# A change to a kernel

A Trainium2 kernel in Tile for eight cores. Each change is traced through the code before it is run; then its result is given, and at the end why.

## The inputs

From the reference program:

~~~python
D_MODEL = 1024
BATCH = 1
SEQ = 1024
DEPTH = 1
DEC_BATCH = 1
DEC_SEQ = 256
PAST_LEN = 128
GRID_W = 64
GDN_HEADS = 4
GDN_DK = 128
GDN_DV = 128
CONV_K = 5
CHUNK = 64
ATT_HEADS = 4
ATT_KV_HEADS = 2
ATT_HD = 128
ATT_GROUP = ATT_HEADS // ATT_KV_HEADS
Q_BLOCK = 128
ROPE_THETA = 10000.0
D_FF = 4 * D_MODEL
EPS = 1e-6
GDN_QK = GDN_HEADS * GDN_DK
GDN_VW = GDN_HEADS * GDN_DV
GDN_CONV_W = 2 * GDN_QK + GDN_VW
ATT_Q = ATT_HEADS * ATT_HD
ATT_KV = ATT_KV_HEADS * ATT_HD
MIX_WIDTH = GDN_VW + ATT_Q
IN_SIZES = (GDN_CONV_W, GDN_VW, GDN_HEADS, GDN_HEADS, GDN_HEADS, GDN_HEADS, ATT_Q, ATT_KV, ATT_KV)
IN_WIDTH = sum(IN_SIZES)
kernel_name = "hybrid_bidir_gdn_axial_gqa_encoder"
_drawn_inputs = setup_float32
def setup_float32(seed: int = 0) -> dict:
    key = jax.random.key(0)
    ks = jax.random.split(key, 20)
    f32 = jnp.float32
    def gain(k, shape):
        return 1.0 + 0.1 * jax.random.normal(k, shape, f32)
    dt = jnp.exp(jax.random.uniform(ks[6], (DEPTH, 2, GDN_HEADS), f32, math.log(0.001), math.log(0.1)))
    dt_bias = dt + jnp.log(-jnp.expm1(-dt))
    A_log = jnp.log(jax.random.uniform(ks[7], (DEPTH, 2, GDN_HEADS), f32, 1.0, 16.0))
    return {
        "x_prompt": jax.random.normal(ks[0], (BATCH, SEQ, D_MODEL), f32),
        "x_sample": jax.random.normal(ks[1], (DEC_BATCH, DEC_SEQ, D_MODEL), f32),
        "norm_mix_pre": gain(ks[2], (DEPTH, D_MODEL)),
        "w_in": jax.random.normal(ks[3], (DEPTH, D_MODEL, IN_WIDTH), f32) * D_MODEL ** -0.5,
        "conv_w": jax.random.normal(ks[4], (DEPTH, CONV_K, GDN_CONV_W), f32) * CONV_K ** -0.5,
        "A_log_f": A_log[:, 0],
        "A_log_b": A_log[:, 1],
        "dt_bias_f": dt_bias[:, 0],
        "dt_bias_b": dt_bias[:, 1],
        "gdn_norm_w": gain(ks[8], (DEPTH, GDN_DV)),
        "q_norm_w": gain(ks[9], (DEPTH, ATT_HD)),
        "k_norm_w": gain(ks[10], (DEPTH, ATT_HD)),
        "w_out": jax.random.normal(ks[11], (DEPTH, MIX_WIDTH, D_MODEL), f32) * MIX_WIDTH ** -0.5,
        "norm_mix_post": gain(ks[12], (DEPTH, D_MODEL)),
        "norm_mlp_pre": gain(ks[13], (DEPTH, D_MODEL)),
        "w_up": jax.random.normal(ks[14], (DEPTH, D_MODEL, D_FF), f32) * D_MODEL ** -0.5,
        "w_down": jax.random.normal(ks[15], (DEPTH, D_FF, D_MODEL), f32) * D_FF ** -0.5,
        "norm_mlp_post": gain(ks[16], (DEPTH, D_MODEL)),
    }
def setup_float32(seed=0):
    import zlib
    import numpy as np
    out = dict(_drawn_inputs(seed))
    spreads = {}
    factors = {'q_norm_w': 3.855, 'k_norm_w': 3.766}
    for name, (base, spread) in spreads.items():
        noise = np.random.default_rng([zlib.crc32(name.encode()), seed]).standard_normal(out[name].shape)
        drawn = base * np.exp(spread * noise) if base else spread * noise
        out[name] = __import__('jax').numpy.asarray(drawn.astype(out[name].dtype))
    for name, factor in factors.items():
        out[name] = (out[name] * factor).astype(out[name].dtype)
    return out
def setup_inputs():
    return {k: jnp.asarray(v).astype(jnp.bfloat16) for k, v in setup_float32(0).items()}
~~~

## The kernel

This version passes the check below. Parts that the changes do not touch are left out, as marked.

~~~python
import numpy as np
import ml_dtypes
from contextlib import ExitStack
from concourse import mybir, bass
import concourse.tile as tile
from concourse.libnrt import PhysicalAddress, get_dma_mask_from_physical, logical_to_physical_core_id
BF = mybir.dt.bfloat16
F32 = mybir.dt.float32
U16 = mybir.dt.uint16
AF = mybir.ActivationFunctionType
# ... lines 11 to 17 stand in the diff
    tgt = arm.logical - arm.logical % 8 + r
    phys = logical_to_physical_core_id(tgt, arm.node_id_4)
    pa = PhysicalAddress.from_phys(phys, node_id=arm.node_id_4)
    return dict(pid=pa.pnc, routing_id=pa.rid, dma_engine_mask=get_dma_mask_from_physical(arm.pa.phys, phys))
def incs_from(arm, r):
    src = logical_to_physical_core_id(arm.logical - arm.logical % 8 + r, arm.node_id_4)
    return bin(get_dma_mask_from_physical(src, arm.pa.phys)).count("1")
def make_tables():
    bf = ml_dtypes.bfloat16
    p = np.arange(128)
    ident = np.eye(128)
    negf = np.where(p[None, :] >= p[:, None], 0.0, -1e30)
    negr = np.where(p[None, :] <= p[:, None], 0.0, -1e30)
    uf = (p[:, None] <= p[None, :]).astype(np.float32)
    ur = (p[:, None] >= p[None, :]).astype(np.float32)
    cb = np.concatenate([ident, negf, negr, np.ones((128, 128)), uf, ur], 1).astype(bf)
    cf = np.concatenate([uf, ur, np.ones((128, 128), np.float32)], 1).astype(np.float32)
    pd = np.zeros((2, 128, 308), np.float32)
    for d in range(2):
        for j in range(128):
            pd[d, 127 - j if d else j, j] = 1
            n = 32 * (3 - j // 32) + j % 32
            pd[d, 127 - n if d else j, 128 + j] = 1
        for j in range(4):
            pd[d, (j ^ 1) if d else j, 256 + j] = 1
        for c in range(47):
# ... lines 44 to 46 left out
            pd[d, r, 260 + c] = 1
    pd = pd.astype(bf)
    msk = np.zeros((128, 2, 7, 64), np.uint16)
    for ty in range(2):
        for l in range(7):
            s = 1 << l
            cols = [c for c in range(128) if (c // s) % 2 == ty]
            for ci, c in enumerate(cols):
                for r in range(128):
# ... lines 56 to 62 stand in the diff
            tt = (1024 if i < 4 else 256) - 1 - n if d else n
            row = (tt // 64).astype(np.float32)[:, None] * inv[None, :]
# ... lines 65 to 72 stand in the diff
        for o, blk in enumerate([d, 2 + d, 1 - d, 3 - d]):
# ... lines 74 to 80 stand in the diff
        self.off, self.made = {}, {}
    def want(self, name, shape, dtype, p0, p1):
        n = int(np.prod(shape[1:])) * (4 if dtype == F32 else 2)
        self.spec.append((name, shape, dtype, p0, p1, (n + 31) // 32 * 32))
    def plan(self):
        placed = []
        for s in sorted(self.spec, key=lambda s: (-s[5], s[3])):
            busy = sorted((o, o + q[5]) for o, q in placed if not (q[4] < s[3] or s[4] < q[3]))
            at = 0
            for a, b in busy:
                if at + s[5] <= a:
                    break
                at = max(at, b)
            assert at + s[5] <= self.limit, (s[0], at, s[5])
            placed.append((at, s))
            self.off[s[0]] = at
        self.top = max(o + s[5] for o, s in placed)
        self.by = {s[0]: s for s in self.spec}
    def get(self, name):
        if name not in self.made:
            _, shape, dtype, _, _, _ = self.by[name]
            self.made[name] = self.pool.tile(list(shape), dtype, name=name, offset=self.off[name])
        return self.made[name]
def kernel(tc, ins, outs):
# ... lines 105 to 112 left out
    V, S, T, G = nc.vector, nc.scalar, nc.tensor, nc.gpsimd
    SYNC = mybir.DependencyInfo(mybir.DependencyClass.Sync, mybir.DependencyReason.DATA)
    NOSYNC = mybir.DependencyInfo(mybir.DependencyClass.NoSync, mybir.DependencyReason.DATA)
    def after(a, b, info=SYNC):
        tc.add_manual_dep(a.ins, b.ins.name, info, reason="order")
    with ExitStack() as ctx:
        ctx.enter_context(nc.allow_non_contiguous_dma(reason="column slices"))
        RP = ctx.enter_context(tc.sbuf_pool(name="rot", bufs=2))
        AP_ = ctx.enter_context(tc.sbuf_pool(name="arena", bufs=1))
        PF = ctx.enter_context(tc.psum_pool(name="pf", bufs=2))
        PR = ctx.enter_context(tc.psum_pool(name="pr", bufs=2))
        PA = ctx.enter_context(tc.psum_pool(name="pa", bufs=2))
        PB = ctx.enter_context(tc.psum_pool(name="pb", bufs=1))
        turn = [0]
        def ps(ty=None):
            if ty is None:
                ty = turn[0] = 1 - turn[0]
            if ty == 0:
                return PF.tile([128, 512], F32, name="psf", tag="psf")
# ... lines 132 to 138 stand in the diff
        W("wu3", [128, 8, 1024], BF, 4, 6)
        W("wo", [128, 8, 1024], BF, 2, 4)
        W("wd0", [128, 8, 1024], BF, 2, 7)
# ... lines 142 to 148 left out
        W("kv", [128, 2, 2, 640], BF, 0, 3)
# ... lines 150 to 154 left out
        W("osnd", [128, 5, 128], BF, 3, 4)
        W("orcv", [128, 5, 128], BF, 0, 4)
        W("cb", [128, 768], BF, 0, 8)
# ... lines 158 to 187 stand in the diff
                W(f"M{l}_{ty}", [128, 5, 128], BF, 0, 3)
            W(f"Xi_{ty}", [128, 5, 128], BF, 0, 3)
            W(f"VK_{ty}", [128, 5, 256], BF, 2, 3)
# ... lines 191 to 195 left out
            W(f"mt_{ty}", [128, 5, 128], BF, 3, 3)
            W(f"qp_{ty}", [128, 5, 128], BF, 3, 3)
        W("junk", [128, 1024], BF, 0, 0)
# ... lines 199 to 207 stand in the diff
            W(n, [128, 8, 160], BF, 4, 5 if n == "mixw" else 7)
        W("hm", [128, 8, 160], BF, 4, 6)
        W("act", [128, 32, 160], BF, 5, 7)
        W("x1t0", [112, 1024], BF, 5, 8)
# ... lines 212 to 218 stand in the diff
            W(n, [128, w], F32, a, b)
        for ty in range(2):
            W(f"gh_{ty}", [128, 10], BF, 2, 3)
# ... lines 222 to 228 stand in the diff
        kvh = nc.s_assert_within(pid >> 2, 0, 1, skip_runtime_bounds_check_because="pid is below 8")
        dd = pid & 1
        cat = [g_("cat0"), g_("cat1")]
        snd = [g_("snd0"), g_("snd1")]
        land, kv, X0, X1 = g_("land"), g_("kv"), g_("X0"), g_("X1")
        G0, Gp, G1, orcv = g_("G0"), g_("Gp"), g_("G1"), g_("orcv")
        x5 = [land[:, 1024 * i:1024 * i + 1024] for i in range(5)]
        hT = land[:, 5120:5120 + 5184].rearrange("p (k t) -> p k t", k=8)
# ... lines 237 to 242 left out
        pl0 = S.preload_act_table_set("silu_and_others")
        with tc.collective(replica_groups=[list(range(8))],
                           shared_outs=[cat[0][:], cat[1][:], land[:], kv[:], X1[:], G1[:], orcv[:]],
                           sems=7) as cc:
            s_att, s_gdn, s_o, s_c1, s_c0, s_f0, s_f1 = cc.sems
            cb, cf, pd, msk = g_("cb"), g_("cf"), g_("pd"), g_("msk")
            ident = cb[:, 0:128]
            neg = [cb[:, 128:256], cb[:, 256:384]]
            ones_b = cb[:, 384:512]
            ub = [cb[:, 512:640], cb[:, 640:768]]
            uu = [cf[:, 0:128], cf[:, 128:256]]
            ones_f = cf[:, 256:384]
            pdir = pd[:, 0:128]
            pdb = pd[:, 128:256]
            mskv = msk[:].bitcast(U16).rearrange("p (a l s) -> p a l s", a=2, l=7)
            sp = ins["x_prompt"][0]
            ss = ins["x_sample"][0]
            dma = nc.sync.dma_start
            wv = g_("wv")
            xh = g_("xh")
            for i in range(4):
                dma(out=x5[i], in_=sp[bass.ds(dd * (896 - 256 * i) + 128 * i, 128), :])
                if i == 0:
                    dma(out=pd[:], in_=d_pd[bass.ds(dd, 1)].squeeze(0))
                    dma(out=wv[0:15, :], in_=ins["conv_w"][0].rearrange("j (g x) -> (j g) x", g=3)[:, bass.ds(hh * 128, 128)])
            dma(out=x5[4], in_=ss[bass.ds(dd * 128, 128), :])
            dma(out=xh[0:2, :], in_=sp[bass.ds(512 - dd * 2, 2), :])
            dma(out=xh[2:4, :], in_=ss[bass.ds(128 - dd * 2, 2), :])
            for j, n in ((3, "norm_mix_pre"), (0, "norm_mix_post"), (1, "norm_mlp_pre"), (2, "norm_mlp_post")):
# ... lines 272 to 278 stand in the diff
            for j, n in enumerate(["A_log_f", "A_log_b", "dt_bias_f", "dt_bias_b"]):
                dma(out=aux[:, 4 * j:4 * j + 4], in_=ins[n][0:1, :].partition_broadcast(128))
            dma(out=wz[:, :, 0:128], in_=wi[:, :, bass.ds(hh * 128 + 1536, 128)])
# ... lines 282 to 290 stand in the diff
            dma(out=msk[:].bitcast(U16), in_=d_msk[:])
            xa, xb = g_("xa"), g_("xb")
            dma(out=xa[:], in_=sp[bass.ds(dd * 512 + hh * 128, 128), :])
            dma(out=xb[:], in_=ss[bass.ds(dd * 128 + hh * 32, 32), :])
# ... lines 295 to 298 left out
            for n in range(2):
                for q in range(2):
                    dma(out=wu[n][:, :, 512 * q:512 * q + 512], in_=wuv[:, :, 1024 * n + 512 * q:1024 * n + 512 * q + 512])
            wcol, diag = g_("wcol"), g_("diag")
            pw = pa()
            pwb = pw[:].bitcast(BF)
            T.transpose(pwb[:, 0:47], wv[:], pd[0:47, 260:307])
            V.tensor_copy(wcol[:], pwb[:, 0:47])
            nwb = wcol[:, 39:47].unsqueeze(2)
# ... lines 308 to 311 left out
            def stat(i):
                s_, n = stage(i)
                if i in (2, 5):
                    junk = g_("junkv")
                    V.scalar_tensor_tensor(junk[0:n, :], s_, 1.0 / 1024, s_, op0=ALU.mult, op1=ALU.mult, accum_out=sst[0:n, i:i + 1])
                else:
                    junk = g_("junk")
# ... lines 319 to 322 left out
            def diag_r(i):
                s_, n = stage(i)
                dr = drs[i] = RP.tile([128, 128], BF, name="dr", tag="dr", bufs=3)
                if i < 5:
                    V.tensor_scalar(dr[:], pdir, rst[:, i:i + 1], None, op0=ALU.mult)
                    pts[i] = []
                    for hf in range(2):
                        pt = ps()
# ... lines 331 to 333 left out
                else:
                    V.tensor_scalar(dr[0:4, 0:4], pd[0:4, 256:260], rst[0:4, i:i + 1], None, op0=ALU.mult)
                    pt = pts[i] = pa()
                    for k in range(8):
                        T.matmul(pt[:, 4 * k:4 * k + 4], lhsT=s_[:, 128 * k:128 * k + 128], rhs=dr[0:4, 0:4], start=True, stop=True)
            def evac(i, hf):
                if i == 5:
                    pv = pts[5][:, 0:32].rearrange("p (k t) -> p k t", k=8)
# ... lines 342 to 344 left out
                pt = pts[i][hf]
# ... lines 346 to 385 left out
            G.tensor_tensor(at3, aux[:].unsqueeze(1).to_broadcast([128, 4, 16]), oh[:, 1], op=ALU.mult)
            V.tensor_reduce(aux4[:], at3, axis=AX.X, op=ALU.add)
            after(V.tensor_tensor(diag[:], ident.unsqueeze(1).to_broadcast([128, 15, 128]),
                                  wcol[:, 0:15].unsqueeze(2).to_broadcast([128, 15, 128]), op=ALU.mult), ev, NOSYNC)
            zs, gates = g_("zs"), g_("gates")
            silus = []
            def base(i):
                return 2 + 128 * i if i < 4 else 518
            for i in range(5):
                pp = pa()
                for k in range(8):
                    T.matmul(pp[:, 0:128], lhsT=hT[:, k, base(i):base(i) + 128], rhs=wz[:, k, :], start=(k == 0), stop=(k == 7))
                silus.append(S.activation(zs[:, i, :], pp[:, 0:128], AF.Silu))
            pT = g_("pT")
            for half in range(2):
                for g in range(3):
                    pp = ps()
                    for k in range(8):
# ... lines 404 to 409 stand in the diff
                    T.matmul(pg_[:, 4 * i:4 * i + 4], lhsT=hT[:, k, base(i):base(i) + 128], rhs=gw[:, k, :], start=(k == 0), stop=(k == 7))
            V.tensor_copy(gates[:], pg_[:, 0:20])
            for i in range(5):
# ... lines 413 to 418 left out
                silus.append(S.activation(X0[:, i, :], pc[:, 0:384], AF.Silu))
            pl1 = S.preload_act_table_set("natural_log_exp_and_others")
# ... lines 421 to 423 left out
            def act(out, in_, func, **kw):
                a = S.activation(out, in_, func, **kw)
                after(a, pl1, NOSYNC)
                return a
# ... lines 428 to 433 stand in the diff
            eb, beta, u, na, gg, ea = v52("eb"), v52("beta"), v52("u"), v52("na"), v52("gg"), g_("ea")
            act(eb, gv[:, :, :, 0], AF.Exp, scale=-1.0)
            V.tensor_scalar(eb, eb, 1.0, None, op0=ALU.add)
            V.reciprocal(beta, eb)
            av = aux4[:].rearrange("p (d c) -> p d c", d=2)
            V.tensor_tensor(u, gv[:, :, :, 1], av[:, :, 1].unsqueeze(1).to_broadcast([128, 5, 2]), op=ALU.add)
            V.scalar_tensor_tensor(na, u, -1.0, u, op0=ALU.mult, op1=ALU.min)
            act(na, na, AF.Exp)
            act(na, na, AF.Ln, bias=1.0)
            V.scalar_tensor_tensor(u, u, 0.0, na, op0=ALU.max, op1=ALU.add)
            act(ea[:], av[:, :, 0], AF.Exp)
            V.scalar_tensor_tensor(gg, u, -1.0, ea[:].unsqueeze(1).to_broadcast([128, 5, 2]), op0=ALU.mult, op1=ALU.mult)
            for dst, o in ((G0, 0), (Gp, 1)):
                V.tensor_copy(dst[:, 0, :], beta[:, :, o])
                V.tensor_copy(dst[:, 1, :], gg[:, :, o])
            sq = g_("sq")
            sl = g_("sl")[:].rearrange("p (a b) -> p a b", a=5)
            for i in range(5):
                V.tensor_tensor(sq[:, i], X0[:, i, 0:256], X0[:, i, 0:256], op=ALU.mult)
                V.tensor_reduce(sl[:, i, :], sq[:, i].rearrange("p (b c) -> p b c", b=2), axis=AX.X, op=ALU.add)
# ... lines 454 to 462 left out
            for arm in tc.SwitchCoreId([mybir.EngineType.Pool]):
                me = arm.logical % 8
                cc.remote_dma(X1[:], X0[:], remote_sem=s_gdn, **peer_of(arm, me ^ 1))
                cc.remote_dma(G1[:], Gp[:], remote_sem=s_gdn, **peer_of(arm, me ^ 1))
                cc.wait_inc(s_gdn, 2 * incs_from(arm, me ^ 1), acquire=[X1[:], G1[:]])
# ... lines 468 to 470 left out
            def gdn_pre(ty):
                X, Gt = XS[ty], GS[ty]
                n = f"_{ty}"
                pg = ps(ty)
# ... lines 475 to 477 left out
                V.tensor_tensor(gq[:], Gt[:, 1, :], gh[:, 0, :], op=ALU.subtract)
                V.tensor_copy(gh[:, 1, :], gq[:])
                V.tensor_tensor(gq[:], gh[:, 0, :], gh[:, 1, :], op=ALU.add)
                T.matmul(pg[:, 0:5], lhsT=uu[ty], rhs=gq[:], start=True, stop=True)
                T.matmul(pg[:, 5:10], lhsT=ones_f, rhs=gq[:], start=True, stop=True)
# ... lines 483 to 489 stand in the diff
                act(ex[:, 2, :], dl[:], AF.Exp)
                V.tensor_scalar(nb[:, 0, :], Gt[:, 0, :], -1.0, None, op0=ALU.mult)
                V.tensor_tensor(nb[:, 1, :], nb[:, 0, :], ex[:, 0, :], op=ALU.mult)
                VK, KB, ke, qd, AQ = g_("VK" + n), g_("KB" + n), g_("ke" + n), g_("qd" + n), g_("AQ" + n)
# ... lines 494 to 500 stand in the diff
                        T.matmul(pe[:, 0:128], lhsT=gh[:, a, c:c + 1].to_broadcast([128, 128]), rhs=ub[ty], start=(a == 0), stop=False)
                    T.matmul(pe[:, 0:128], lhsT=ident, rhs=neg[ty], start=False, stop=True)
                    ET = RP.tile([128, 128], BF, name="ET", tag="ET", bufs=3)
                    act(ET[:], pe[:, 0:128], AF.Exp, bias=ngc[:, c:c + 1])
                    ptb = pe[:, 128:320].bitcast(BF)
                    T.transpose(ptb[:, 0:128], k_[:, c], ident)
                    T.transpose(ptb[:, 128:256], KB[:, c, :], ident)
                    T.transpose(ptb[:, 256:384], q_[:, c], ident)
                    TT = RP.tile([128, 384], BF, name="TT", tag="TT", bufs=3)
                    if c % 2:
                        S.copy(TT[:], ptb[:, 0:384])
                    else:
                        V.tensor_copy(TT[:], ptb[:, 0:384])
                    pq = ps(ty)
                    T.matmul(pq[:, 0:256], lhsT=TT[:, 0:128], rhs=TT[:, 128:384], start=True, stop=True)
# ... lines 516 to 522 stand in the diff
                ex = EX[ty]
                q_, k_, v_ = X[:, :, 0:128], X[:, :, 128:256], X[:, :, 256:384]
                def bc(a):
                    return a.unsqueeze(2).to_broadcast([128, 5, 128])
                G.tensor_tensor(VKs[ty][:, :, 0:128], v_, bc(Gt[:, 0, :]), op=ALU.mult)
                G.tensor_tensor(VKs[ty][:, :, 128:256], k_, bc(nb[:, 1, :]), op=ALU.mult)
                G.tensor_tensor(KE[ty][:], k_, bc(ex[:, 2, :]), op=ALU.mult)
                G.tensor_tensor(QD[ty][:], q_, bc(ex[:, 0, :]), op=ALU.mult)
            def inv_level(ty, l):
                s = 1 << l
                e, lt = ty, 1 - ty
                AQ, Xi, Ti, M = QK[ty], g_(f"Xi_{ty}"), g_(f"M0_{ty}"), g_(f"M{l}_{ty}")
                def cols(ap, w):
                    return ap.rearrange("p (n two s) -> p n two s", two=2, s=s)[:, :, w, :]
                def colsc(t, w):
                    return t[:].rearrange("p c (n two s) -> p (c n) two s", two=2, s=s)[:, :, w, :]
                pm = ps(ty)
                for c in range(5):
                    s_ = ident if l == 0 else Ti[:, c, :]
                    T.matmul(pm[:, 64 * c:64 * c + 64], lhsT=AQ[:, c, 0, :], rhs=cols(s_, e), start=True, stop=True)
                V.copy_predicated(colsc(M, e).rearrange("p (c n) s -> p c n s", c=5),
                                  mskv[:, ty, l, :].rearrange("p (n s) -> p n s", s=s).unsqueeze(1).to_broadcast([128, 5, 64 // s, s]),
                                  pm[:, 0:320].rearrange("p (c n s) -> p c n s", c=5, s=s))
                if 0 < l < 6:
                    pq = ps(ty)
                    for c in range(5):
                        T.matmul(pq[:, 64 * c:64 * c + 64], lhsT=Xi[:, c, :], rhs=cols(M[:, c, :], e), start=True, stop=True)
                    S.copy(colsc(Ti, e), pq[:, 0:320].rearrange("p (n s) -> p n s", s=s))
                px = ps(ty)
                for c in range(5):
                    T.matmul(px[:, 64 * c:64 * c + 64], lhsT=M[:, c, :], rhs=cols(Xi[:, c, :], lt), start=True, stop=True)
                S.copy(colsc(Xi, lt), px[:, 0:320].rearrange("p (n s) -> p n s", s=s))
            def gdn_post(ty):
                n = f"_{ty}"
                uw, mt, qp, Xi = g_("uw" + n), g_("mt" + n), g_("qp" + n), g_("Xi" + n)
                AQ, ke, qd, ex = QK[ty], KE[ty], QD[ty], EX[ty]
                for c in (range(5) if ty == 0 else (3, 2, 1, 4, 0)):
                    pu = ps(ty)
                    T.matmul(pu[:, 0:256], lhsT=Xi[:, c, :], rhs=VKs[ty][:, c, :], start=True, stop=True)
                    S.copy(uw[:, c, :], pu[:, 0:256])
                    pz = ps(ty)
                    T.matmul(pz[:, 0:128], lhsT=qd[:, c, :], rhs=ident, start=True, stop=False)
                    T.matmul(pz[:, 0:128], lhsT=uw[:, c, 128:256], rhs=AQ[:, c, 1, :], start=False, stop=True)
                    T.matmul(pz[:, 128:256], lhsT=uw[:, c, 128:256], rhs=ke[:, c, :], start=True, stop=True)
                    S.copy(qp[:, c, :], pz[:, 0:128])
                    V.scalar_tensor_tensor(mt[:, c, :], ident, ex[:, 1, c:c + 1], pz[:, 128:256], op0=ALU.mult, op1=ALU.add)
                UW[ty], MT[ty], QP[ty] = uw, mt, qp
            oown, osnd = g_("oown"), g_("osnd")
            def scan(seq, first):
                S_prev = None
                for ty, c in seq:
                    S_new = None
                    if (ty, c) != seq[-1]:
# ... lines 576 to 579 left out
                        S_new = RP.tile([128, 128], BF, name=f"S{first}", tag=f"S{first}", bufs=3)
                        V.tensor_copy(S_new[:], pn[:, 0:128])
                    po = ps(0)
                    T.matmul(po[:, 0:128], lhsT=QK[ty][:, c, 1, :], rhs=UW[ty][:, c, 0:128], start=True, stop=S_prev is None)
                    if S_prev is not None:
# ... lines 585 to 640 stand in the diff
            for q in range(2):
# ... lines 642 to 650 stand in the diff
                pb = PB.tile([128, 1024], F32, name="pb", tag="pb")
                if i < 4:
                    nk = 8
                    T.matmul(pb[:, 0:512], lhsT=qT[:, i, :], rhs=kv[:, 0, 0, 0:512], start=True, stop=True)
                    T.matmul(pb[:, 512:1024], lhsT=qT[:, i, :], rhs=kv[:, 1, 0, 0:512], start=True, stop=True)
                    vs = [kv[:, a, 1, 128 * t:128 * t + 128] for a in range(2) for t in range(4)]
                else:
                    nk = 2
                    T.matmul(pb[:, 0:128], lhsT=qT[:, i, :], rhs=kv[:, 0, 0, 512:640], start=True, stop=True)
                    T.matmul(pb[:, 128:256], lhsT=qT[:, i, :], rhs=kv[:, 1, 0, 512:640], start=True, stop=True)
                    vs = [kv[:, a, 1, 512:640] for a in range(2)]
# ... lines 662 to 671 stand in the diff
                    T.transpose(ptb[:, 128 * k:128 * k + 128], pr[:, 128 * k:128 * k + 128], ident)
                prT = RP.tile([128, 1024], BF, name="prT", tag="prT", bufs=1)
                V.tensor_copy(prT[:, 0:nn], ptb[:, 0:nn])
                po = pa()
                for k in range(nk):
                    T.matmul(po[:, 0:128], lhsT=prT[:, 128 * k:128 * k + 128], rhs=vs[k], start=(k == 0), stop=(k == nk - 1))
                V.reciprocal(sm[:], sm[:])
                oo = RP.tile([128, 128], BF, name="oo", tag="oo")
                V.tensor_scalar(oo[:], po[:, 0:128], sm[:], None, op0=ALU.mult)
                pf = pa()
# ... lines 682 to 689 left out
            def cat_exchange(kind, sem):
                for arm in tc.SwitchCoreId([mybir.EngineType.Pool]):
                    me = arm.logical % 8
                    d, h = me & 1, me >> 1
                    tot = 0
                    for k in range(1, 4):
                        t = (h + k) % 4
                        cc.remote_dma(cat[kind][:, h, :], snd[kind][:, slot(t, d), :], remote_sem=sem, **peer_of(arm, 2 * t + d))
                        tot += incs_from(arm, 2 * t + d)
                    G.tensor_copy(cat[kind][:, h, :], snd[kind][:, slot(h, d), :])
# ... lines 700 to 721 stand in the diff
                cc.wait_inc(s_o, incs_from(arm, me ^ 1), acquire=[orcv[:]])
            cat_exchange(1, s_c1)
            so, og = g_("so"), g_("og")
            V.tensor_tensor(oown[:], oown[:], orcv[:], op=ALU.add)
            for i in range(5):
                jk = RP.tile([128, 128], BF, name="junks", tag="junks")
                S.activation(jk[:], oown[:, i, :], AF.Square, accum_out=so[:, i:i + 1])
            rsqrt_act(so[:], so[:], 1.0 / 128)
            pt = pa()
            ptb = pt[:].bitcast(BF)
            for i in range(5):
                V.scalar_tensor_tensor(og[:, i, :], oown[:, i, :], so[:, i:i + 1], zs[:, i, :], op0=ALU.mult, op1=ALU.mult)
                ogt = T.transpose(ptb[:, 128 * i:128 * i + 128], og[:, i, :], pdir if i < 4 else pdb)
            V.tensor_copy(snd[0][:, :, 0:128], ptb[:, 0:512].rearrange("p (a b) -> p a b", a=4))
            V.tensor_copy(snd[0][:, :, 128:160], ptb[:, 512:640].rearrange("p (a b) -> p a b", a=4))
# ... lines 737 to 739 left out
            pbw = PB.tile([128, 1024], F32, name="pb", tag="pb")
# ... lines 741 to 749 left out
            pr = pa()
# ... lines 751 to 779 left out
            def up(g):
                pp = ps()
# ... lines 782 to 807 left out
            for b, (t0, nt) in enumerate(TB):
                pt = pa()
                ptb = pt[:].bitcast(BF)
# ... lines 811 to 818 left out
            for b, (t0, nt) in enumerate(TB):
                mg = [(0, 4), (4, 4)] if b == 0 else [(0, 4), (4, 4)]
                pss = pa()
                pt = pa()
                ptb = pt[:].bitcast(BF)
                for m0, nm in mg:
                    pp = ps()
# ... lines 826 to 841 left out
                for arm in tc.SwitchCoreId([mybir.EngineType.Pool]):
                    me = arm.logical % 8
                    sem = (s_f0, s_f1)[b]
                    if me == 0:
                        cc.wait_inc(sem, sum(incs_from(arm, s) for s in range(1, 8)), acquire=[land[:]])
                    else:
                        d, h = me & 1, me >> 1
                        if b == 0:
                            c0 = 1024 * (h + 4 * d)
                            dst = land[0:112, c0:c0 + 1024]
                        else:
                            dst = land[64 * d:64 * d + 48, 8192 + 1024 * h:9216 + 1024 * h]
                        cc.remote_dma(dst, fin[b], remote_sem=sem, **peer_of(arm, 0))
# ... lines 855 to 865 left out
~~~

## The check

Each version is built for the chip and then run in the instruction-level simulator with its race detector on. The run must end, and the outputs must be finite and agree with the reference within bounds. A version can fail by a data race, a semaphore race, a deadlock, NaN or inf, wrong values, a read of memory that it has not written, or a refusal by the build. The simulator fills memory that was never written with NaN and refuses most reads of bytes that still belong to an earlier tile. Tile gives a tile its slot at its first write; tiles of one tag take their slots in the order in which the code first writes them, while other ready work may be reordered; a deadlock over slots is found when the kernel is built. The race detector takes semaphore waits and drains, with what follows from them, as order. Queue order serves between TensorE's matmuls and transposes, except in the row-tile case below; on another engine it does not order a compute instruction's write after an earlier compute instruction's read, whatever the distance. It also counts as data races, when nothing orders them, two engines on one PSUM bank and 32-partition quadrant, reads included; two matmuls from different row tiles of one tiling mode into one bank and quadrant; and two Pool instructions in which different Q7 cores both read or both write the same 16 partitions, the cores being counted from each operand's start partition. A wait on an engine's compute instruction covers its earlier compute instructions. Most reads of SBUF or PSUM bytes last written under another tensor's name are refused, padding included.

## Change 1, to the kernel above

~~~diff
--- before.py
+++ after.py
@@ -11,7 +11,6 @@
 ALU = mybir.AluOpType
 AX = mybir.AxisListType
 EPS = 1e-6
-DBG = None
 def input_shard_spec():
     return {}
 def peer_of(arm, r):
@@ -56,7 +55,7 @@
                     if r // (2 * s) == c // (2 * s) and (r // s) % 2 != ty:
                         msk[r, ty, l, ci] = 1
     inv = 10000.0 ** (-np.arange(32, dtype=np.float32) / 32).astype(np.float32)
-    rope = np.zeros((2, 128, 5, 2, 2, 32), np.float32)
+    rope = np.zeros((2, 128, 5, 3, 2, 32), np.float32)
     for d in range(2):
         for i in range(5):
             n = (128 * i + p) if i < 4 else p
@@ -65,8 +64,10 @@
             col = (tt % 64).astype(np.float32)[:, None] * inv[None, :]
             rope[d, :, i, 0, 0] = np.cos(row)
             rope[d, :, i, 0, 1] = np.cos(col)
-            rope[d, :, i, 1, 0] = np.sin(row)
-            rope[d, :, i, 1, 1] = np.sin(col)
+            rope[d, :, i, 1, 0] = -np.sin(row)
+            rope[d, :, i, 1, 1] = -np.sin(col)
+            rope[d, :, i, 2, 0] = np.sin(row)
+            rope[d, :, i, 2, 1] = np.sin(col)
     oh = np.zeros((8, 2, 4, 16), np.float32)
     for c in range(8):
         d, h = c & 1, c >> 1
@@ -74,7 +75,7 @@
             oh[c, 0, o, 4 * blk + h] = 1
             oh[c, 1, o, 4 * blk + h] = 1
     oh = oh.reshape(8, 128).astype(bf)
-    return cb, cf, pd, msk.reshape(128, 896), rope.reshape(2, 128, 640), oh
+    return cb, cf, pd, msk.reshape(128, 896), rope.reshape(2, 128, 960), oh
 class Arena:
     def __init__(self, pool, limit):
         self.pool, self.limit, self.spec = pool, limit, []
@@ -132,7 +133,7 @@
             return PR.tile([128, 512], F32, name="psr", tag="psr")
         def pa():
             return PA.tile([128, 512], F32, name="psa", tag="psa")
-        A = Arena(AP_, 196000)
+        A = Arena(AP_, 199936)
         W = A.want
         for n in range(3):
             W(f"wu{n}", [128, 8, 1024], BF, 0, 5 if n < 1 else 6)
@@ -158,30 +159,35 @@
         W("cf", [128, 384], F32, 0, 3)
         W("pd", [128, 308], BF, 0, 4)
         W("msk", [128, 896], BF, 0, 3)
-        W("xa", [128, 1024], BF, 0, 3)
-        W("xb", [32, 1024], BF, 0, 3)
+        W("xa", [128, 1024], BF, 0, 1)
+        W("xb", [32, 1024], BF, 0, 1)
         W("wcol", [128, 47], F32, 0, 8)
         W("diag", [128, 15, 128], BF, 0, 1)
         W("rowb", [128, 3, 128], BF, 0, 1)
-        W("rstq", [128, 5, 2], F32, 1, 3)
+        W("rstq", [128, 5], F32, 1, 3)
+        W("rstk", [128, 5], F32, 1, 2)
         W("zs", [128, 5, 128], BF, 1, 4)
         W("qT", [128, 5, 128], BF, 1, 3)
         W("xh", [4, 1024], BF, 0, 0)
         W("wg", [128, 8, 3, 128], BF, 0, 1)
-        W("wt", [128, 8, 384], BF, 0, 1)
+        W("wtq", [128, 8, 128], BF, 0, 2)
+        W("wtk", [128, 8, 256], BF, 0, 1)
         W("wz", [128, 8, 128], BF, 0, 1)
         W("gw", [128, 8, 4], BF, 0, 1)
         W("wgt", [128, 8, 16], BF, 0, 1)
         W("pT", [128, 3, 648], BF, 1, 1)
-        W("rope", [128, 5, 2, 2, 32], F32, 0, 1)
-        W("ctab", [128, 5, 2, 2, 2, 32], F32, 0, 1)
-        W("stab", [128, 5, 2, 2, 2, 32], F32, 0, 1)
+        W("rope", [128, 5, 3, 2, 32], F32, 0, 1)
+        for qk in range(2):
+            W(f"ctab{qk}", [128, 5, 2, 2, 32], F32, 0, 2)
+            W(f"stab{qk}", [128, 5, 2, 2, 32], F32, 0, 2)
         W("oh", [128, 2, 4, 16], BF, 0, 1)
         W("aux", [128, 16], BF, 0, 1)
         W("wv", [47, 128], BF, 0, 0)
         W("gtmp", [128, 8, 4, 16], F32, 0, 0)
         W("sq", [128, 5, 256], BF, 1, 1)
-        W("qk16", [128, 5, 2, 128], BF, 1, 2)
+        W("q16", [128, 5, 128], BF, 1, 2)
+        W("k16", [128, 5, 128], BF, 1, 2)
+        W("t2", [128, 5, 128], F32, 1, 2)
         W("xk", [128, 5, 128], F32, 1, 2)
         for ty in range(2):
             for l in range(7):
@@ -199,9 +205,9 @@
         W("junkv", [128, 1024], BF, 0, 0)
         W("oown", [128, 5, 128], F32, 3, 4)
         W("og", [128, 5, 128], BF, 4, 4)
-        W("xT", [128, 8, 160], BF, 3, 5)
-        W("xw", [128, 8, 160], BF, 3, 4)
-        W("wpp", [128, 8], F32, 3, 4)
+        W("xT", [128, 8, 160], BF, 0, 5)
+        W("xw", [128, 8, 160], BF, 0, 4)
+        W("wpp", [128, 8], F32, 0, 4)
         W("mix2", [128, 8, 160], BF, 4, 5)
         W("r1b", [128, 160], BF, 4, 5)
         for n in ("sqm", "mixw", "x1"):
@@ -212,7 +218,7 @@
         W("x1t1", [48, 1024], BF, 5, 8)
         W("fw", [128, 8, 160], BF, 7, 8)
         small = [("tick", 1, 2, 2), ("epsc", 1, 0, 8), ("sst", 6, 0, 0), ("rst", 6, 0, 0), ("gws", 32, 0, 0), ("atmp", 64, 0, 0), ("aux4", 4, 0, 2),
-                 ("ssqk", 10, 1, 2), ("eb", 10, 1, 2), ("beta", 10, 1, 2), ("u", 10, 1, 2), ("na", 10, 1, 2), ("ea", 2, 1, 2),
+                 ("ssq", 5, 1, 2), ("ssk", 5, 1, 2), ("eb", 10, 1, 2), ("beta", 10, 1, 2), ("u", 10, 1, 2), ("na", 10, 1, 2), ("ea", 2, 1, 2),
                  ("gg", 10, 1, 2), ("sl", 10, 1, 2), ("so", 5, 3, 4), ("mhalf", 6, 0, 0), ("gates", 20, 1, 2),
                  ("r1", 160, 4, 4), ("sA", 2, 5, 8), ("r22", 2, 5, 8), ("sF0", 1, 7, 8), ("sF1", 1, 7, 8)]
         for n, w, a, b in small:
@@ -222,7 +228,6 @@
             for n, w in (("gq", 5), ("gc", 10), ("ngc", 5), ("ex", 15), ("dl", 5), ("nb", 10)):
                 W(f"{n}_{ty}", [128, w], F32, 2, 3)
         A.plan()
-        print("arena top", A.top)
         g_ = A.get
         pid = nc.sync.partition_id()
         hh = nc.s_assert_within(pid >> 1, 0, 3, skip_runtime_bounds_check_because="pid is below 8")
@@ -272,7 +277,7 @@
                 G.dma_start(out=wv[15 + 8 * j:23 + 8 * j, :], in_=ins[n][0].rearrange("(k p) -> k p", p=128))
             dma(out=cb[:], in_=d_cb[:])
             wi = ins["w_in"][0].rearrange("(k p) c -> p k c", p=128)
-            wg, wt, wz, wgt = g_("wg"), g_("wt"), g_("wz"), g_("wgt")
+            wg, wtq, wtk, wz, wgt = g_("wg"), g_("wtq"), g_("wtk"), g_("wz"), g_("wgt")
             oh, aux, rowb, rope = g_("oh"), g_("aux"), g_("rowb"), g_("rope")
             dma(out=wgt[:], in_=wi[:, :, 2048:2064])
             dma(out=oh[:], in_=d_oh[bass.ds(pid, 1), :].partition_broadcast(128))
@@ -282,9 +287,9 @@
             for g in range(3):
                 dma(out=wg[:, :, g, :], in_=wi[:, :, bass.ds(hh * 128 + 512 * g, 128)])
             dma(out=cf[:], in_=d_cf[:])
-            dma(out=wt[:, :, 0:128], in_=wi[:, :, bass.ds(hh * 128 + 2064, 128)])
-            dma(out=wt[:, :, 128:256], in_=wi[:, :, bass.ds(kvh * 128 + 2576, 128)])
-            dma(out=wt[:, :, 256:384], in_=wi[:, :, bass.ds(kvh * 128 + 2832, 128)])
+            dma(out=wtk[:, :, 0:128], in_=wi[:, :, bass.ds(kvh * 128 + 2576, 128)])
+            dma(out=wtk[:, :, 128:256], in_=wi[:, :, bass.ds(kvh * 128 + 2832, 128)])
+            dma(out=wtq[:], in_=wi[:, :, bass.ds(hh * 128 + 2064, 128)])
             for j, n in enumerate(["gdn_norm_w", "q_norm_w", "k_norm_w"]):
                 dma(out=rowb[:, j, :], in_=ins[n][0:1, :].partition_broadcast(128))
             dma(out=rope[:].rearrange("p a b c d -> p (a b c d)"), in_=d_rope[bass.ds(dd, 1)].squeeze(0))
@@ -404,6 +409,21 @@
                         T.matmul(pp[:, 0:324], lhsT=wg[:, k, g, :], rhs=hT[:, k, 324 * half:324 * half + 324],
                                  start=(k == 0), stop=(k == 7))
                     S.copy(pT[:, g, 324 * half:324 * half + 324], pp[:, 0:324])
+            xT = g_("xT")
+            pt = pa()
+            ptb = pt[:].bitcast(BF)
+            for k in range(8):
+                T.transpose(ptb[:, 128 * k:128 * k + 128], xa[:, 128 * k:128 * k + 128], ident)
+            V.tensor_copy(xT[:, :, 0:128], ptb.rearrange("p (k t) -> p k t", k=8))
+            pt = pa()
+            ptb = pt[:].bitcast(BF)
+            for k in range(8):
+                T.transpose(ptb[:, 32 * k:32 * k + 32], xb[:, 128 * k:128 * k + 128], ident[0:32, 0:32])
+            V.tensor_copy(xT[:, :, 128:160], ptb[:, 0:256].rearrange("p (k t) -> p k t", k=8))
+            xw = g_("xw")
+            wpp = g_("wpp")
+            V.tensor_tensor(wpp[:], wcol[:, 15:23], wcol[:, 23:31], op=ALU.mult)
+            V.tensor_tensor(xw[:], xT[:], wcol[:, 23:31].unsqueeze(2).to_broadcast([128, 8, 160]), op=ALU.mult)
             pg_ = pa()
             for i in range(5):
                 for k in range(8):
@@ -428,6 +448,72 @@
             def rsqrt_act(out, in_, scale):
                 act(out, in_, AF.Ln, bias=epsc[0:in_.shape[0], :], scale=scale)
                 act(out, out, AF.Exp, scale=-0.5)
+            tabs = []
+            for qk in range(2):
+                ct, st = g_(f"ctab{qk}"), g_(f"stab{qk}")
+                tabs.append((ct[:].rearrange("p i a j f -> p i (a j f)"), st))
+                w4 = rowb[:, 1 + qk, :].rearrange("p (a j f) -> p a j f", a=2, j=2)
+                for j in range(2):
+                    V.tensor_tensor(ct[:, :, :, j, :], rope[:, :, 0], w4[:, :, j, :].unsqueeze(1).to_broadcast([128, 5, 2, 32]), op=ALU.mult)
+                    V.tensor_tensor(st[:, :, :, j, :], rope[:, :, 1 + j], w4[:, :, 1 - j, :].unsqueeze(1).to_broadcast([128, 5, 2, 32]), op=ALU.mult)
+            xk, t2 = g_("xk"), g_("t2")
+            def rotate(qk, i0, n, src, dst):
+                ct, st = tabs[qk]
+                V.tensor_tensor(xk[:, i0:i0 + n], src, ct[:, i0:i0 + n], op=ALU.mult)
+                sv = src.rearrange("p i (a j f) -> p i a j f", a=2, j=2)
+                tv = t2[:, i0:i0 + n].rearrange("p i (a j f) -> p i a j f", a=2, j=2)
+                for j in range(2):
+                    V.tensor_tensor(tv[:, :, :, j], sv[:, :, :, 1 - j], st[:, i0:i0 + n, :, j], op=ALU.mult)
+                G.tensor_tensor(dst[:, i0:i0 + n], xk[:, i0:i0 + n], t2[:, i0:i0 + n], op=ALU.add)
+            def square_sums(i0, n, src, ss_):
+                for i in range(n):
+                    junk = RP.tile([128, 128], BF, name="junks", tag="junks")
+                    act(junk[:], src[:, i], AF.Square, accum_out=ss_[:, i0 + i:i0 + i + 1])
+            def kv_matmuls():
+                pk = PB.tile([128, 1024], F32, name="pb", tag="pb")
+                p4 = pa()
+                for i in range(5):
+                    dst = pk[:, 256 * i:256 * i + 256] if i < 4 else p4[:, 0:256]
+                    for k in range(8):
+                        T.matmul(dst, lhsT=hT[:, k, base(i):base(i) + 128], rhs=wtk[:, k, :], start=(k == 0), stop=(k == 7))
+                return pk, p4
+            def kv_finish(pk, p4):
+                ssk, rstk, k16 = g_("ssk"), g_("rstk"), g_("k16")
+                for i0, n, t in ((0, 4, pk), (4, 1, p4)):
+                    tv = t[:, 0:256 * n].rearrange("p (i c) -> p i c", i=n)
+                    S.copy(kv[:, 0, 1, 128 * i0:128 * (i0 + n)].rearrange("p (i c) -> p i c", i=n), tv[:, :, 128:256])
+                    square_sums(i0, n, tv[:, :, 0:128], ssk)
+                    rotate(1, i0, n, tv[:, :, 0:128], xk)
+                rsqrt_act(rstk[:], ssk[:], 1.0 / 128)
+                V.tensor_tensor(k16[:], xk[:], rstk[:].unsqueeze(2).to_broadcast([128, 5, 128]), op=ALU.mult)
+                pt = pa()
+                ptb = pt[:].bitcast(BF)
+                for i in range(5):
+                    T.transpose(ptb[:, 128 * i:128 * i + 128], k16[:, i, :], ident)
+                V.tensor_copy(kv[:, 0, 0, :], ptb[:, 0:640])
+                for arm in tc.SwitchCoreId([mybir.EngineType.Pool]):
+                    me = arm.logical % 8
+                    cc.remote_dma(kv[:, 1], kv[:, 0], remote_sem=s_att, **peer_of(arm, me ^ 1))
+            rstq, qT = g_("rstq"), g_("qT")
+            def queries():
+                ssq, q16 = g_("ssq"), g_("q16")
+                for i0, n in ((0, 4), (4, 1)):
+                    pq = pa()
+                    for i in range(n):
+                        for k in range(8):
+                            T.matmul(pq[:, 128 * i:128 * i + 128], lhsT=hT[:, k, base(i0 + i):base(i0 + i) + 128], rhs=wtq[:, k, :],
+                                     start=(k == 0), stop=(k == 7))
+                    tv = pq[:, 0:128 * n].rearrange("p (i c) -> p i c", i=n)
+                    square_sums(i0, n, tv, ssq)
+                    rotate(0, i0, n, tv, q16)
+                rsqrt_act(rstq[:], ssq[:], 1.0 / 128)
+                V.tensor_scalar(rstq[:], rstq[:], 128.0 ** -0.5, None, op0=ALU.mult)
+                pt = pa()
+                ptb = pt[:].bitcast(BF)
+                for i in range(5):
+                    T.transpose(ptb[:, 128 * i:128 * i + 128], q16[:, i, :], ident)
+                S.copy(qT[:], ptb[:, 0:640].rearrange("p (i c) -> p i c", i=5))
+            pk, p4 = kv_matmuls()
             gv = gates[:].rearrange("p (i d c) -> p i d c", i=5, d=2)
             def v52(n):
                 return g_(n)[:].rearrange("p (i d) -> p i d", i=5)
@@ -483,7 +569,7 @@
                 gc, ngc, dl = g_("gc" + n), g_("ngc" + n), g_("dl" + n)
                 ex = g_("ex" + n)[:].rearrange("p (a b) -> p a b", a=3)
                 nb = g_("nb" + n)[:].rearrange("p (a b) -> p a b", a=2)
-                first = V.tensor_copy(gc[:], pg[:, 0:10])
+                V.tensor_copy(gc[:], pg[:, 0:10])
                 V.tensor_scalar(ngc[:], gc[:, 0:5], -1.0, None, op0=ALU.mult)
                 V.tensor_tensor(dl[:], gc[:, 5:10], gc[:, 0:5], op=ALU.subtract)
                 act(g_("ex" + n)[:, 0:10], gc[:], AF.Exp)
@@ -494,7 +580,7 @@
                 q_, k_, v_ = X[:, :, 0:128], X[:, :, 128:256], X[:, :, 256:384]
                 def bc(a):
                     return a.unsqueeze(2).to_broadcast([128, 5, 128])
-                for c in range(5):
+                def chunk(c):
                     V.tensor_scalar(KB[:, c, :], k_[:, c], nb[:, 0, c:c + 1], None, op0=ALU.mult)
                     pe = ps(ty)
                     for a in range(2):
@@ -516,7 +602,7 @@
                     V.tensor_tensor(AQ[:, c], pq[:, 0:256].rearrange("p (a b) -> p a b", a=2),
                                     ET[:].unsqueeze(1).to_broadcast([128, 2, 128]), op=ALU.mult)
                 EX[ty], QD[ty], VKs[ty], KE[ty], QK[ty] = ex, qd, VK, ke, AQ
-                return first
+                return chunk
             def gdn_scale(ty):
                 X, Gt = XS[ty], GS[ty]
                 nb = g_(f"nb_{ty}")[:].rearrange("p (a b) -> p a b", a=2)
@@ -585,56 +671,27 @@
                         T.matmul(po[:, 0:128], lhsT=QP[ty][:, c, :], rhs=S_prev[:], start=False, stop=True)
                     S.copy((oown if ty == 0 else osnd)[:, c, :], po[:, 0:128])
                     S_prev = S_new
-            gdn_pre(0)
+            pre_f = gdn_pre(0)
+            pre_f(0)
+            pre_r = gdn_pre(1)
+            for c in range(4):
+                pre_r(c)
+                pre_f(c + 1)
+            pre_r(4)
+            kv_finish(pk, p4)
+            queries()
+            gdn_scale(0)
+            gdn_scale(1)
             for l in range(7):
                 inv_level(0, l)
-            ctab, stab = g_("ctab"), g_("stab")
-            for qk in range(2):
-                w4 = rowb[:, 1 + qk, :].rearrange("p (a j f) -> p a j f", a=2, j=2)
-                for j in range(2):
-                    V.tensor_tensor(ctab[:, :, qk, :, j, :], rope[:, :, 0], w4[:, :, j, :].unsqueeze(1).to_broadcast([128, 5, 2, 32]), op=ALU.mult)
-                    V.tensor_tensor(stab[:, :, qk, :, j, :], rope[:, :, 1], w4[:, :, 1 - j, :].unsqueeze(1).to_broadcast([128, 5, 2, 32]), op=ALU.mult)
-            ssqk, qk16, xk, rstq, qT = g_("ssqk"), g_("qk16"), g_("xk"), g_("rstq"), g_("qT")
-            for i in range(5):
-                pp = pa()
-                for k in range(8):
-                    T.matmul(pp[:, 0:384], lhsT=hT[:, k, base(i):base(i) + 128], rhs=wt[:, k, :], start=(k == 0), stop=(k == 7))
-                S.copy(kv[:, 0, 1, 128 * i:128 * i + 128], pp[:, 256:384])
-                for qk in range(2):
-                    junk = RP.tile([128, 128], BF, name="junks", tag="junks")
-                    S.activation(junk[:], pp[:, 128 * qk:128 * qk + 128], AF.Square, accum_out=ssqk[:, 2 * i + qk:2 * i + qk + 1])
-                t1 = RP.tile([128, 2, 2, 2, 32], F32, name="t1", tag="t1")
-                t2 = RP.tile([128, 2, 2, 2, 32], F32, name="t2", tag="t2")
-                pv = pp[:, 0:256].rearrange("p (q a j f) -> p (q a) j f", q=2, a=2, j=2)
-                sv = stab[:, i].rearrange("p q a j f -> p (q a) j f")
-                t2v = t2[:].rearrange("p q a j f -> p (q a) j f")
-                V.tensor_tensor(t1[:].rearrange("p q a j f -> p (q a j f)"), pp[:, 0:256],
-                                ctab[:, i].rearrange("p q a j f -> p (q a j f)"), op=ALU.mult)
-                for j in range(2):
-                    V.tensor_tensor(t2v[:, :, j, :], pv[:, :, 1 - j, :], sv[:, :, j, :], op=ALU.mult)
-                for qk in range(2):
-                    o4 = (qk16[:, i, 0, :] if qk == 0 else xk[:, i, :]).rearrange("p (a j f) -> p a j f", a=2, j=2)
-                    G.tensor_tensor(o4[:, :, 0, :], t1[:, qk, :, 0, :], t2[:, qk, :, 0, :], op=ALU.subtract)
-                    G.tensor_tensor(o4[:, :, 1, :], t1[:, qk, :, 1, :], t2[:, qk, :, 1, :], op=ALU.add)
-            rsqrt_act(rstq[:].rearrange("p a b -> p (a b)"), ssqk[:], 1.0 / 128)
-            for i in range(5):
-                V.tensor_scalar(qk16[:, i, 1, :], xk[:, i, :], rstq[:, i, 1:2], None, op0=ALU.mult)
-                pt = pa()
-                ptb = pt[:].bitcast(BF)
-                T.transpose(ptb[:, 0:128], qk16[:, i, 0, :], ident)
-                T.transpose(ptb[:, 128:256], qk16[:, i, 1, :], ident)
-                S.copy(qT[:, i, :], ptb[:, 0:128])
-                V.tensor_copy(kv[:, 0, 0, 128 * i:128 * i + 128], ptb[:, 128:256])
-            V.tensor_scalar(rstq[:], rstq[:], 128.0 ** -0.5, None, op0=ALU.mult)
+                inv_level(1, l)
+            V.tensor_tensor(zs[:], zs[:], rowb[:, 0, :].unsqueeze(1).to_broadcast([128, 5, 128]), op=ALU.mult)
             for arm in tc.SwitchCoreId([mybir.EngineType.Pool]):
                 me = arm.logical % 8
-                cc.remote_dma(kv[:, 1], kv[:, 0], remote_sem=s_att, **peer_of(arm, me ^ 1))
                 cc.wait_inc(s_att, incs_from(arm, me ^ 1), acquire=[kv[:, 1]])
             got = G.tensor_copy(g_("tick")[:], kv[:, 1, 0, 0:1])
-            gdn_pre(1)
-            gdn_scale(0)
-            gdn_scale(1)
             gdn_post(0)
+            gdn_post(1)
             wo, wd0 = g_("wo"), g_("wd0")
             for q in range(2):
                 after(dma(out=wu[2][:, :, 512 * q:512 * q + 512], in_=wuv[:, :, 2048 + 512 * q:2560 + 512 * q]), got)
@@ -642,9 +699,6 @@
                 after(dma(out=wo[:, 4 * q:4 * q + 4], in_=wov[:, 4 * q:4 * q + 4]), got)
             for q in range(2):
                 after(dma(out=wd0[:, 4 * q:4 * q + 4], in_=wdv[:, 4 * q:4 * q + 4]), got)
-            for l in range(7):
-                inv_level(1, l)
-            gdn_post(1)
             scan([(0, 0), (0, 1), (0, 2), (0, 3), (1, 3), (1, 2), (1, 1), (1, 0)], 0)
             scan([(0, 4), (1, 4)], 1)
             def attend(i):
@@ -662,10 +716,10 @@
                 nn = nk * 128
                 mx = RP.tile([128, 1], F32, name="mx", tag="mx")
                 V.tensor_reduce(mx[:], pb[:, 0:nn], axis=AX.X, op=ALU.max)
-                V.scalar_tensor_tensor(mx[:], mx[:], -1.0, rstq[:, i, 0:1], op0=ALU.mult, op1=ALU.mult)
+                V.scalar_tensor_tensor(mx[:], mx[:], -1.0, rstq[:, i:i + 1], op0=ALU.mult, op1=ALU.mult)
                 pr = RP.tile([128, 1024], BF, name="pr", tag="pr", bufs=1)
                 sm = RP.tile([128, 1], F32, name="sm", tag="sm")
-                act(pr[:, 0:nn], pb[:, 0:nn], AF.Exp, bias=mx[:], scale=rstq[:, i, 0:1], accum_out=sm[:])
+                act(pr[:, 0:nn], pb[:, 0:nn], AF.Exp, bias=mx[:], scale=rstq[:, i:i + 1], accum_out=sm[:])
                 pt = pa()
                 ptb = pt[:].bitcast(BF)
                 for k in range(nk):
@@ -700,22 +754,6 @@
                     cc.wait_inc(sem, tot, acquire=[cat[kind][:]])
             for i in range(5):
                 attend(i)
-            V.tensor_tensor(zs[:], zs[:], rowb[:, 0, :].unsqueeze(1).to_broadcast([128, 5, 128]), op=ALU.mult)
-            xT = g_("xT")
-            pt = pa()
-            ptb = pt[:].bitcast(BF)
-            for k in range(8):
-                T.transpose(ptb[:, 128 * k:128 * k + 128], xa[:, 128 * k:128 * k + 128], ident)
-            V.tensor_copy(xT[:, :, 0:128], ptb.rearrange("p (k t) -> p k t", k=8))
-            pt = pa()
-            ptb = pt[:].bitcast(BF)
-            for k in range(8):
-                T.transpose(ptb[:, 32 * k:32 * k + 32], xb[:, 128 * k:128 * k + 128], ident[0:32, 0:32])
-            V.tensor_copy(xT[:, :, 128:160], ptb[:, 0:256].rearrange("p (k t) -> p k t", k=8))
-            xw = g_("xw")
-            wpp = g_("wpp")
-            V.tensor_tensor(wpp[:], wcol[:, 15:23], wcol[:, 23:31], op=ALU.mult)
-            V.tensor_tensor(xw[:], xT[:], wcol[:, 23:31].unsqueeze(2).to_broadcast([128, 8, 160]), op=ALU.mult)
             for arm in tc.SwitchCoreId([mybir.EngineType.Pool]):
                 me = arm.logical % 8
                 cc.remote_dma(orcv[:], osnd[:], remote_sem=s_o, **peer_of(arm, me ^ 1))
~~~

### Trace

1. Hunks in order.
   - `DBG` is dropped.
   - `rope` gets three planes and 960 columns.
   - The arena limit goes from 196000 to 199936.
   - `xa`/`xb` end at phase 1. `wt` splits into `wtq`/`wtk`, `ctab`/`stab` split per q/k, `q16`, `k16`, `t2`, `rstk`, `ssq` and `ssk` are new, and `xT`/`xw`/`wpp` start at phase 0.
   - The weight DMAs are re-sliced.
   - The `xT`/`xw` block moves before the gate matmuls (tag `psa`).
   - `rotate`, `kv_matmuls`, `kv_finish` and `queries` are new (tags `pb`, `psa`, `junks`; semaphore `s_att`).
   - `gdn_pre` returns `chunk`; the two directions interleave in `gdn_pre` and `inv_level`.
   - The old attention block and late `xT` block go. The `zs` multiply moves earlier. `rstq` loses a dim.

2. Rope arithmetic. The old code formed `x0*c - x1*s` and `x1*c + x0*s`. The new one multiplies the swapped half by `rope[:, :, 1 + j]`, which is `-sin` for j=0 and `+sin` for j=1, then adds. The weight is `w4[:, :, 1 - j, :]` as before. 5·3·2·32 = 960 matches the table reshape and the `rope` tile. The declaration of `d_rope` is left out. Signs and shapes agree.

3. Weight slices. Column starts are 1536+512+16 = 2064 for q, 2576 for k and 2832 for v. `wtk` holds k in 0:128 and v in 128:256; `kv_finish` takes v from `tv[:, :, 128:256]` and k from `tv[:, :, 0:128]`. The right halves are used.

4. Space. The arena limit rises by 3936 bytes. From the rotating pool, tags `t1` and `t2` disappear: each was 256 fp32 = 1024 bytes with 2 bufs, 4096 bytes together. The pool sum falls by 160 bytes if the arena fills its new limit. Whether `plan` stays under 199936 cannot be added up, since several `W` lines are left out.

5. Moved `xT` block. `xa`, `xb` and `cb` are loaded by earlier DMAs and `wcol` by `V.tensor_copy(wcol[:], ...)`, all above the new place. 8·128 bf16 = 2048 bytes fills one bank. `xw` and `wpp` are declared 0–4 and `xT` 0–5, so their later readers still find these bytes under these names.

6. `kv_matmuls`. `pk` has 1024 fp32, two banks. For i=0, columns 0:256 accumulate over k=0..7 and finish before i=1 starts at 256 in the same bank; i=2,3 use the second bank; i=4 goes to `p4`. The Trainium skill's PSUM page says `first_mm` clears bits of the whole bank, not data, so a later start harms only a group still open. TensorE runs these groups in order and none is open.

7. Does holding `pk` and `p4` across `gdn_pre` starve a tag? `pb` has one buffer and its next user is `attend`, after `kv_finish`. `psa` has two; the printed `gdn_pre` takes only `ps(ty)`. `kv_finish` reads `p4` before taking `pt`, and `queries` takes three tiles, each read out in turn. Lines 454–462 are not visible. No printed line needs a third live `psa` slot. The banks are 2+2+2+2 = 8.

8. `rotate` legality. Trip (0,4): `src` is [128,4,128] in PSUM, `ct` is in SBUF and the output `xk` is in SBUF, so one PSUM input. The swapped view is [128,4,2,32], three free dims, within the three 3-D patterns of `tensor_tensor`. The Pool add reads `xk` and `t2`, both SBUF. Trip (4,1) covers index 4. All five rows of `xk` and `t2` are written before use.

9. Could `queries` overwrite `xk` too soon? `rotate(0, ...)` rewrites `xk` after `V.tensor_tensor(k16[:], xk[:], ...)` read it and after Pool updated it in place. These are accesses of one named tile, so write-after-read edges are tracked and get semaphores. ScalarE and VectorE reads of `pk` and `p4` are also kept apart per bank within one tensor. No unordered pair remains there.

10. Norms. `square_sums` gives `ssk` columns 0..3, then 4; likewise `ssq`. `rstk` multiplies `xk` into `k16`; `rstq` is scaled by 128^-0.5 and read as `rstq[:, i:i + 1]`. Five transposes take 640 bf16 = 1280 bytes, inside a bank. `kv[:, 0, 0, :]` has 640 columns. The values match the old per-i form.

11. `s_att`. The send now sits in `kv_finish`, the wait in a later arm. Each core sends once and waits once for `incs_from(arm, me ^ 1)`. Both cores send `s_gdn` before waiting for it, then send `kv` before waiting for `s_att`; no circle forms. `kv` begins at phase 0, so no earlier tile owns the landing bytes. `attend` reads `kv[:, 1]` after the acquire, which the removed block had beside the send and the new block keeps.

12. `chunk` order: f0, r0, f1, r1, ..., r3, f4, r4. Each takes `pe` and `pq` from its own direction's two buffers; `ET` and `TT` rotate over three and are consumed within the chunk. `EX`, `QK` and the rest are assigned before `return chunk`, so `gdn_scale` and `inv_level` find them. `inv_level(0, l)` and `inv_level(1, l)` touch separate `M`, `Xi` and PSUM tags.

13. Lifetimes. `rowb` is declared 0–1 but is read by the `zs` multiply after `inv_level`. Could a phase-2 tile take its bytes first? The tile would wait for `rowb`'s release, and the `zs` multiply needs only `zs` (phases 1–4) and `rowb`, nothing from phase 2, so it can be scheduled ahead. `ctab`, `wtq`, `q16` and `t2` end at 2, and printed phase-3 tiles such as `mt` and `qp` are first written in `gdn_post`, after `queries`. The `rowb` placement is unseen and remains a modest deadlock risk.

14. Weighing. No certain fault appears. The riskiest new access is the reuse of `xk` by `queries`, closed by tracking on the one named tile `xk`. Left over are the arena fit and the `rowb` overlap, neither shown to fail. The forecast is that the version should pass.

Verdict before the run: it passes the check (chance of passing: 77 in 100).

### Result

The version passed the check.

## Why change 1 passed

A near version deadlocked:

~~~text
concourse.bass_interp.DeadlockException: Deadlock detected!
Tile wd3_10496 (needed by I-10599, InstDMACopy from kernel.py::835) is waiting for a slot of tag 'offset=24576 bytes=16384 bufs=1 align_bytes=32' of pool 'arena' (bufs=1); all of that tag's slots are held by wu0_189.
Tile k16_2481 (needed by I-2504, InstTensorTensor from kernel.py::488) is waiting for a slot of tag 'offset=133632 bytes=1280 bufs=1 align_bytes=32' of pool 'arena' (bufs=1); live tiles on the bytes of that tag's free slots: AQ_0_2302.
[cut]
~~~

From that version to this one:

~~~diff
--- before.py
+++ after.py
@@ -134,5 +134,5 @@
         def pa():
             return PA.tile([128, 512], F32, name="psa", tag="psa")
-        A = Arena(AP_, 196000)
+        A = Arena(AP_, 199936)
         W = A.want
         for n in range(3):
@@ -179,6 +179,6 @@
         W("rope", [128, 5, 3, 2, 32], F32, 0, 1)
         for qk in range(2):
-            W(f"ctab{qk}", [128, 5, 2, 2, 32], F32, 0, 2 - qk)
-            W(f"stab{qk}", [128, 5, 2, 2, 32], F32, 0, 2 - qk)
+            W(f"ctab{qk}", [128, 5, 2, 2, 32], F32, 0, 2)
+            W(f"stab{qk}", [128, 5, 2, 2, 32], F32, 0, 2)
         W("oh", [128, 2, 4, 16], BF, 0, 1)
         W("aux", [128, 16], BF, 0, 1)
@@ -187,5 +187,5 @@
         W("sq", [128, 5, 256], BF, 1, 1)
         W("q16", [128, 5, 128], BF, 1, 2)
-        W("k16", [128, 5, 128], BF, 1, 1)
+        W("k16", [128, 5, 128], BF, 1, 2)
         W("t2", [128, 5, 128], F32, 1, 2)
         W("xk", [128, 5, 128], F32, 1, 2)
~~~

The easiest place to break is arena lifetime. The new `k16` is first written in `kv_finish`, and the code calls that only after `pre_f(0)` to `pre_r(4)`, which write `AQ`. `plan` lets two names share bytes when their phase ranges do not meet (`not (q[4] < s[3] or s[4] < q[3])`), so a range that falls short of the real order of use can deadlock the build.

The line that keeps this right is `W("k16", [128, 5, 128], BF, 1, 2)`. The near version declared 1, 1. `k16` was then placed at offset 133632, 1280 bytes (5·128·2), on bytes that `AQ_0` occupied. The message shows I-2504, an InstTensorTensor, at line 488 the `k16[:]` multiply by `rstk`, waiting while `AQ_0_2302` is live. `AQ_0` is read until `scan`, by `QK[ty][:, c, 1, :]`, so it could not leave early. What tied its release back to `k16` is cut from the message; phase-3 tiles waiting for attention scratch are a likely link. The `wd3`/`wu0` line is likely downstream.

With the end at 2, `plan` keeps `k16` apart from tiles live in phase 2. `plan` kept its rule in both versions; the range it was given for `k16` was too short for the order of writes, as the message shows. The same diff also ends `ctab1` and `stab1` at 2 and raises the arena limit; the printed part of the message names neither, and the run does not test them apart. The build found the deadlock, so no program reached a chip.

The trace in hindsight. No step's finding is false here. Step 11 speaks of each core waiting at `cc.wait_inc`, but that call only announces a count and holds no engine; this core's later accesses of the buffers in `acquire=` do the waiting, and its finding of no circle stands. Step 13 came nearest: it asked about declared phases against the order of writes, and cleared `ctab`, `wtq`, `q16` and `t2` because they "end at 2". It left out `k16`, the name the near version's message blames. Its `rowb` doubt and step 4's arena fit are settled by the pass: the build placed everything and found no deadlock. The space sums hold: 2·2·1024 = 4096 bytes freed against 3936 added, 160 less. Step 14 called `xk` the riskiest access, while the near version broke on `k16`. Steps 4, 7 and 13 rested partly on left-out lines, and step 2 on the left-out `d_rope` declaration; the pass bears them out in the simulator.

To carry over. When a block moves past others in a kernel whose arena shares bytes by declared phases, check for each scratch tile that its range covers the phase of the tiles written before its first write that are still live then and cannot be released without it, as `k16` after `AQ` shows.
